# A change to a kernel

A Trainium2 kernel in raw Bass. Each change is traced through the code before it is run; then its result is given, and at the end why.

## The inputs

From the reference program:

~~~python
D_MODEL = 1024
BATCH = 1
SEQ = 512
DEPTH = 2
DEC_BATCH = 8
DEC_SEQ = 1
PAST_LEN = 1024
PAGE_SIZE = 128
SB_HEADS = 8
SB_HEAD_DIM = 64
D_SB = SB_HEADS * SB_HEAD_DIM
Q_BLOCK = 128
SB_BIAS_INIT = -7.0
POOL_WINDOWS = (2, 4, 8, 16)
N_POOL_GROUPS = len(POOL_WINDOWS)
D_POOL = D_MODEL // 2
POOL_GD = D_POOL // N_POOL_GROUPS
POOL_HIST = max(POOL_WINDOWS) - 1
D_CONV = D_MODEL
CONV_WIDTH = 31
CONV_HIST = CONV_WIDTH - 1
N_EXPERT_GROUPS = 4
EXPERTS_PER_GROUP = 4
N_EXPERTS = N_EXPERT_GROUPS * EXPERTS_PER_GROUP
TOP_K_IN_GROUP = 2
D_EXPERT = D_MODEL // 2
D_PLE = 256
N_AB_LAYERS = (DEPTH + 1) // 2
N_C_LAYERS = DEPTH // 2
EPS = 1e-6
kernel_name = 'stickbreak_pool_conformer_hmoe_decoder_step'
~~~

The reference program's inputs, by name, type and shape:

~~~text
x_prompt: float32 [1, 512, 1024]
x_sample: float32 [8, 1, 1024]
p_prompt: float32 [2, 1, 512, 256]
p_sample: float32 [2, 8, 1, 256]
cache_k: float32 [1, 80, 128, 8, 64]
cache_v: float32 [1, 80, 128, 8, 64]
state_pool: float32 [1, 8, 15, 512]
state_conv: float32 [1, 8, 30, 1024]
page_table: int32 [8, 8]
norm_mix: float32 [2, 1024]
norm_ffn: float32 [2, 1024]
norm_final: float32 [1024]
w_in_ab: float32 [1, 1024, 2048]
sb_bias: float32 [1, 8]
w_pool: float32 [1, 4, 128, 128]
pool_scale: float32 [1, 512]
w_out_ab: float32 [1, 1024, 1024]
w_in_c: float32 [1, 1024, 2048]
w_dw: float32 [1, 31, 1024]
b_dw: float32 [1, 1024]
ln_g_c: float32 [1, 1024]
ln_b_c: float32 [1, 1024]
w_out_c: float32 [1, 1024, 1024]
w_rg: float32 [2, 1024, 4]
b_rg: float32 [2, 4]
w_re: float32 [2, 1024, 16]
b_re: float32 [2, 16]
w_gate_e: float32 [2, 16, 1024, 512]
w_up_e: float32 [2, 16, 1024, 512]
w_down_e: float32 [2, 16, 512, 1024]
w_ple: float32 [2, 256, 1024]
w_ple_gate: float32 [2, 1024, 1024]
b_ple_gate: float32 [2, 1024]
g_ple_gate: float32 [2, 1024]
~~~

## The kernel

This version passes the check below. Parts that the changes do not touch are left out, as marked.

~~~python
from contextlib import ExitStack
import concourse.bass as bass
from concourse import mybir
ALU = mybir.AluOpType
ACT = mybir.ActivationFunctionType
F32 = mybir.dt.float32
R32 = mybir.dt.float32r
I32 = mybir.dt.int32
AX = mybir.AxisListType.X
P = 128
D = 1024
KT = D // P
TP, TS = 512, 8
T = TP + TS
HALF = T // 2
RT, NRT = 104, 5
SBH, DH = 8, 64
PAGES, PAGE = 8, 128
KEYS = 8
PIECES = 4
SUB = PAGE // KEYS
N_PHYS = 80
DPOOL, PW = 512, (2, 4, 8, 16)
HIST = 15
CW, CHIST = 31, 30
NG, NPG = 4, 4
NE = NG * NPG
F = 512
FT = F // P
DPLE = 256
EPS = 1e-6
CAP = 128
BLK = 5
EXTRA = (2 * T - 1) // CAP
UNUSED = float(1 << 20)
RING = 6
HU = 2048
# ... lines 38 to 44 stand in the diff
MULT = 1.0 / D
G_MIX, G_FFN, G_FIN, B_DW, LN_G, LN_B, B_PG, G_PG, P_SC = 0, 16, 32, 40, 48, 56, 64, 80, 96
N_PRM = 100
def unit_plan():
    units = [("w_in_ab", c) for c in (0, 1, 3, 2)]
    units += [("k", b) for b in range(TS)] + [("v", b) for b in range(TS)]
    units += [("w_out_ab", c) for c in range(2)]
    first_expert = []
    for layer in range(2):
        if layer:
            units += [("w_in_c", c) for c in (0, 2, 1, 3)] + [("w_out_c", c) for c in range(2)]
        first_expert.append(len(units))
        units += [("gate", layer, 0), ("up", layer, 0)]
        for e in range(1, NE):
            units += [("gate", layer, e), ("up", layer, e), ("down", layer, e - 1)]
        units += [("down", layer, NE - 1)]
        units += [("w_ple", layer), ("y", layer, 0), ("y", layer, 1), ("w_pg", layer, 0), ("w_pg", layer, 1)]
        units += [("gparts", layer, 0), ("glow", layer), ("gparts", layer, 1)]
    return units, first_expert
UNITS, FIRST_EXPERT = unit_plan()
UNIT = {u: n for n, u in enumerate(UNITS)}
SLOT = [n % RING for n in range(len(UNITS))]
# ... lines 67 to 76 left out
def dense_plan():
    order = [("x", i, "dve") for i in range(5)] + [("params", 0, "dve")]
    def norm(i):
        order.append(("norm", i, "act"))
    def moe(layer):
        order.append(("logits", layer, "act"))
        norm(1 if layer == 0 else 4)
        order.append(("turned", layer, "dve"))
        order.extend(("rows", (layer, i), "act") for i in range(NRT))
        order.append(("rank", layer, "dve"))
        order.append(("table", layer, "dve"))
        order.extend(("pT", (layer, i), "act") for i in range(2))
        for m in range(KT):
            order.append(("pvalue", (layer, m), "dve"))
            if m >= 4:
                order.append(("combine", (layer, m - 4), "dve"))
        order.append(("combine", (layer, 4), "dve"))
    def ple(layer):
        order.append(("pgate", (layer, 0), "dve"))
        norm(2 if layer == 0 else 5)
        order.extend(("pgate", (layer, m), "dve") for m in range(1, KT))
    norm(0)
    order += [("q", m, "act") for m in range(4)] + [("qrow", 0, "act")]
    order += [("k", m, "act") for m in range(4)] + [("krow", i, "act") for i in range(3)]
    order += [("u", m, "act") for m in range(4)] + [("srow", 0, "act"), ("urow", 0, "dve")]
    order += [("v", i, "act") for i in range(3)]
# ... lines 103 to 112 stand in the diff
        order += [("convp", m + 1, "act")] if m + 1 < KT else []
        order += [("conv", m, "act")]
    order += [("mean", 0, "act"), ("var", 0, "act")]
    order += [("woutc", m, "dve") for m in range(KT)]
    moe(1)
    ple(1)
    norm(6)
    order += [("y", i, "act") for i in range(5)]
    jobs, drains = {}, {"act": 0, "dve": 0}
    for n, (name, i, engine) in enumerate(order):
        drains[engine] += 1
        jobs[(name, i)] = (n, engine, drains[engine])
    return jobs
JOBS = dense_plan()
BY_NUMBER = sorted(JOBS.values())
def decoder_step(nc, a, out):
    with ExitStack() as ctx:
        def sb(name, shape, dt=F32):
            return ctx.enter_context(nc.sbuf_tensor(name, shape, dt))
        def sb_parts(name, shape):
            with nc.sbuf_tensor(name, shape, F32) as whole:
                pass
# ... lines 135 to 146 left out
        hT = sb("hT", [P, KT, T])
        xnT, xnT_r = sb_parts("xnT", [P, KT, T])
        slots = [sb_parts(f"ring{i}", [P, 4096]) for i in range(RING)]
        sq = sb("sq", [P, 2, 528])
        rms = sb("rms", [P, T])
        rstd = sb("rstd", [P, T])
        ident = sb("ident", [P, P])
        tri = sb("tri", [P, P])
        before = sb("before", [P, P])
        ones = sb("ones", [P, P])
        prm = sb("prm", [P, N_PRM])
# ... lines 158 to 173 left out
        after = sb("after", [P, P])
        fold = sb("fold", [P, NG + NE])
        arena, arena_r = sb_parts("arena", [P, 16100])
# ... lines 177 to 206 left out
        zs3 = [zs[:, 0, :], zs[:, 1, :], xnT[:, 4:KT, :].rearrange("p k t -> p (k t)")[:, 0:1280]]
# ... lines 208 to 278 left out
        ch_rows = shaped(arena[0:120, ar.at:ar.at + 2 * D], (2, D))
        diag = ar(PAIRS, P)
        csig = ar(2, T)
# ... lines 282 to 284 left out
        flat_x = xnT[:].rearrange("p k t -> p (k t)")
# ... lines 286 to 296 left out
        s_filled = sem("s_filled")
        s_drained = {"act": sem("s_drained_act"), "dve": sem("s_drained_dve")}
        s_dve = sem("s_dve")
# ... lines 300 to 303 left out
        s_xn = sem("s_xn")
# ... lines 305 to 343 left out
        s_cin, s_chs = sem("s_cin"), sem("s_chs")
        s_csig, s_cu = sem("s_csig"), sem("s_cu")
# ... lines 346 to 355 left out
        def fill_wait(pe, name, i):
            n = JOBS[(name, i)][0]
            if n >= 4:
                _, engine, count = BY_NUMBER[n - 4]
                pe.wait_ge(s_drained[engine], count)
            return slot(n)
        def drain_wait(eng, name, i):
            n = JOBS[(name, i)][0]
            eng.wait_ge(s_filled, n + 1)
            return slot(n)
# ... lines 366 to 375 left out
        def h_wait(eng, upd, k):
            if upd == "x":
                eng.wait_ge(s_drained["dve"], JOBS[("x", 4)][2])
            elif upd[:3] == "ple":
                eng.wait_ge(s_h, 8 * int(upd[3]) + k + 1)
            else:
                job = ("combine", (int(upd[3]), 4)) if upd[:3] == "moe" else (upd, k)
                eng.wait_ge(s_drained["dve"], JOBS[job][2])
# ... lines 384 to 389 left out
        def used_wait(eng, n):
# ... lines 391 to 400 left out
            else:
                last = {"w_in_ab": lambda c: ("qkvu"[c], 2 if c == 2 else 3), "w_out_ab": lambda c: ("wout", 4 * c + 3),
                        "w_in_c": lambda c: ("ca", 4 * (c % 2) + 3), "w_out_c": lambda c: ("woutc", 4 * c + 3),
# ... lines 404 to 517 left out
        def _(pool):
# ... lines 519 to 526 left out
            def link(ins):
                steps[0] += 1
                ins.then_inc(s_pool, 1)
                pool.wait_ge(s_pool, steps[0])
# ... lines 531 to 607 left out
            for layer in range(2):
# ... lines 609 to 689 left out
                if layer == 0:
                    pool.wait_ge(s_filled, JOBS[("combine", (layer, 4))][0] + 1)
                    hs = a["state_conv"][0].rearrange("(g b) r c -> g (b r) c", g=2)
                    for g in range(2):
                        pool.dma_start(ch_rows[:, g, :], hs[g]).then_inc(s_cin, 16)
                    h_wait(pool, "ple0", KT - 1)
# ... lines 696 to 709 left out
        def _(act):
            steps = [0]
            def link(ins):
                steps[0] += 1
                ins.then_inc(s_act, 1)
                act.wait_ge(s_act, steps[0])
            for name, row in (("norm_mix", G_MIX), ("norm_ffn", G_FFN), ("b_ple_gate", B_PG), ("g_ple_gate", G_PG)):
# ... lines 717 to 723 left out
            def copy_out(name, i, dst, src_of):
                s = drain_wait(act, name, i)
                nc.scalar.activation(dst, src_of(s), ACT.Copy).then_inc(s_drained["act"], 1)
            def halves(s):
                return s[:, :, 0:HALF]
            def square(q, k, src):
                if k >= 2:
                    act.wait_ge(s_sqadd, 8 * q + k - 1)
                nc.scalar.activation(sq[:, k % 2, 0:T], src[:, k, :], ACT.Square).then_inc(s_sq, 1)
            def norm(i, upd, squared=0):
                for k in range(squared, KT):
                    h_wait(act, upd, k)
                    square(i + (i > 3), k, hT)
                s = drain_wait(act, "norm", i)
                nc.scalar.activation(rms[:].rearrange("p (a b) -> p a b", a=2), halves(s), ACT.Sqrt,
                                     bias=eps[:], scale=MULT).then_inc(s_drained["act"], 1)
            act.wait_ge(s_const, 1)
            norm(0, "x")
            two = lambda t: t.rearrange("p (a b) -> p a b", a=2)
            for m in range(4):
                copy_out("q", m, two(qT[:, m, :]), halves)
            copy_out("qrow", 0, q_row[:, 0, :], lambda s: s[0:TS, 0, :])
            for m in range(4):
                copy_out("k", m, two(kT[:, m, :]), halves)
# ... lines 748 to 750 left out
            for m in range(4):
                copy_out("u", m, two(up[:, m, PAD:PAD + T]), halves)
# ... lines 753 to 758 left out
            act.wait_ge(s_pooled, 1)
            act.wait_ge(s_kout, 64)
            z = ps_flat[:, 0:1280]
            def weights(h):
                act.wait_ge(s_dd, h + 1)
                nc.scalar.activation(zs3[h % 3], zs3[h % 3], ACT.Exp).then_inc(s_we, 1)
            for h in range(SBH):
                zb, eb = zs3[h % 3], ex[:, h % 2, :]
                act.wait_ge(s_zf, h + 1)
                if h >= 3:
                    act.wait_ge(s_pv, h - 2)
                nc.scalar.activation(zb, z, ACT.Identity, bias=sbb[:, h:h + 1], scale=DH ** -0.5).then_inc(s_zs, 1)
                act.wait_ge(s_ab, h + 1)
                link(nc.scalar.activation(eb, eb, ACT.Exp))
                nc.scalar.activation(eb, eb, ACT.Ln, bias=one[:], scale=1.0).then_inc(s_ln, 1)
                if h:
                    weights(h - 1)
                if h == 0:
                    act.wait_ge(s_za, 1)
                    link(nc.scalar.activation(flat(zl), flat(zl), ACT.Exp))
                    nc.scalar.activation(flat(zl), flat(zl), ACT.Ln, bias=one[:], scale=1.0).then_inc(s_zw, 1)
                if h == 1:
                    act.wait_ge(s_za, 2)
# ... lines 782 to 787 stand in the diff
                for k in range(KT):
                    h_wait(act, upd, k)
                    square(i + (i > 3), k, hT)
                    nc.scalar.activation(hg[:, k, :], hT[:, k, :], ACT.Copy,
                                         scale=prm[:, G_FFN + 8 * layer + k:G_FFN + 8 * layer + k + 1]).then_inc(s_hg, 1)
                copy_out("logits", layer, two(lparts), halves)
                norm(i, upd, squared=KT)
                act.wait_ge(s_rtok, layer + 1)
                for i in range(NRT):
                    s = drain_wait(act, "rows", (layer, i))
                    par = i % 2
                    seen = (3 if par == 0 else 2) * layer + i // 2
                    if seen:
                        act.wait_ge(s_xr[par], 16 * seen)
                    nc.scalar.activation(xr[:, par, :].rearrange("p (a b) -> p a b", a=2), s[0:RT, :, :],
                                         ACT.Copy, scale=rs[:, 21, i:i + 1]).then_inc(s_drained["act"], 1)
                    act.wait_ge(s_drained["act"], JOBS[("rows", (layer, i))][2])
                    act.dma_start(x_rows[layer][i * RT:(i + 1) * RT, :], xr[:, par, :]).then_inc(s_xr[par], 16)
                for n in range(2):
                    act.wait_ge(s_ri, 2 * layer + n + 1)
                    v = rs[:, 0, :] if n == 0 else rs[:, 1, 0:NRT]
                    nc.scalar.activation(v, v, ACT.Exp).then_inc(s_ro, 1)
                u0 = FIRST_EXPERT[layer]
                def high_part(hu0, j, free=True):
# ... lines 812 to 817 left out
                    nc.scalar.activation(high[hu0 % 4], unit(n)[:, at:at + HU], ACT.Copy).then_inc(s_hi, 1)
                def turn_tokens(e, base=NE * layer):
                    act.wait_ge(s_xtf, base + e + 1)
                    nc.scalar.activation(xgT_r, ps[:, 6:8, :].rearrange("p a (k c) -> p (a k) c", c=CAP),
                                         ACT.Copy).then_inc(s_xt, 1)
                def result(e, par, j, base=NE * layer):
# ... lines 824 to 826 left out
                    nc.scalar.activation(yo[:, par, :].rearrange("p (a b) -> p a b", a=2), ps[:, 2:4, :], ACT.Copy
                                         ).then_inc(s_y, 1)
                def expert_step(e0, j, last=False, base=NE * layer):
# ... lines 830 to 846 left out
                    nc.scalar.activation(hidT_r, ps[:, 4, :].rearrange("p (k c) -> p k c", c=CAP),
                                         ACT.Copy).then_inc(s_ht, 1)
# ... lines 849 to 868 left out
                with act.If(more > 0):
                    with act.Fori(0, EXTRA) as n:
                        column = act.value_load(extra[0:1, 0, bass.ds(n, 1)], min_val=0, max_val=NE * BLK - 1)
                        with act.If(column > 0):
                            act.wait_ge(o["xtf"], n + 1)
                            nc.scalar.activation(xgT, ps[:, 6:8, :].rearrange("p a (k c) -> p (a k) c", c=CAP),
                                                 ACT.Copy).then_inc(o["xt"], 1)
# ... lines 876 to 878 left out
                            nc.scalar.activation(hidT, ps[:, 4, :].rearrange("p (k c) -> p k c", c=CAP),
                                                 ACT.Copy).then_inc(o["ht"], 1)
                s = drain_wait(act, "pT", (layer, 0))
                nc.scalar.activation(pT[:, :, 0:TP], s, ACT.Copy).then_inc(s_drained["act"], 1)
                s = drain_wait(act, "pT", (layer, 1))
                nc.scalar.activation(pT[:, :, TP:T], s[:, 0, 0:16].rearrange("p (k c) -> p k c", k=2),
                                     ACT.Copy).then_inc(s_drained["act"], 1)
                def gate_high(q):
# ... lines 887 to 892 left out
                    nc.scalar.activation(hi, w, ACT.Copy).then_inc(s_whi, 1)
# ... lines 894 to 896 left out
                for i in range(4):
                    act.wait_ge(s_yg[i], 32 * (layer + 1))
                    nc.scalar.activation(y0[:, i * D:(i + 1) * D], y0[:, i * D:(i + 1) * D], ACT.Copy,
                                         scale=w128[:, 0, i:i + 1]).then_inc(s_ya, 1)
                act.wait_ge(s_yg[4], 16 * (layer + 1))
                nc.scalar.activation(y8[:, 0, :], y8[:, 0, :], ACT.Copy, scale=w8[:, 0:1]).then_inc(s_ya, 1)
                for k in range(KT):
                    h_wait(act, f"moe{layer}", k)
                    nc.scalar.activation(gx_hi[:, k, :], hT[:, k, 0:TP], ACT.Copy,
                                         scale=prm[:, G_PG + 8 * layer + k:G_PG + 8 * layer + k + 1]).then_inc(s_xhi, 1)
                    if k in (1, 2):
                        square(2 if layer == 0 else 6, k - 1, hT)
                for k in range(2, KT):
                    square(2 if layer == 0 else 6, k, hT)
                gate_high(1)
                act.wait_ge(s_gpf, 2 * layer + 1)
                s = slot(JOBS[("pgate", (layer, 0))][0])
                nc.scalar.activation(part, s[:, 1, :], ACT.Copy).then_inc(s_gpart, 1)
                norm(2 if layer == 0 else 5, f"moe{layer}", squared=KT)
                for m in range(KT):
                    if m == 4:
                        act.wait_ge(s_gpf, 2 * layer + 2)
                        s = slot(JOBS[("pgate", (layer, 4))][0])
                        nc.scalar.activation(part, s[:, 1, :], ACT.Copy).then_inc(s_gpart, 1)
                    act.wait_ge(s_drained["dve"], JOBS[("pgate", (layer, m))][2])
                    nc.scalar.activation(sig[:, m % 2, :], sig[:, m % 2, :], ACT.Sigmoid,
                                         bias=prm[:, B_PG + 8 * layer + m:B_PG + 8 * layer + m + 1]
                                         ).then_inc(s_gsig, 1)
                    if m in (1, 3):
                        gate_high(m // 2 + 2)
# ... lines 927 to 940 stand in the diff
                def pair_weights(m):
                    k = m - CONV_DVE
                    for r in range(PAIRS):
                        if k:
                            act.wait_ge(s_dused, PAIRS * (k - 1) + r + 1)
                        nc.scalar.activation(diag[:, r, 0:64], fold64, ACT.Copy, scale=wdw[:, m, 2 * r:2 * r + 1])
                        if r < PAIRS - 1:
                            nc.scalar.activation(diag[:, r, 64:P], fold64, ACT.Copy,
                                                 scale=wdw[:, m, 2 * r + 1:2 * r + 2]).then_inc(s_diag, 1)
                        else:
                            nc.scalar.activation(diag[:, r, 64:P], fold64, ACT.Copy, scale=0.0)
                            nc.scalar.activation(dlast[:, k, :], ident[:], ACT.Copy,
                                                 scale=wdw[:, m, CW - 1:CW]).then_inc(s_diag, 1)
                def pair_sums(m):
                    copy_out("convp", m, pairs[m % 2], lambda s: s)
                def folded(m):
                    s = drain_wait(act, "conv", m)
                    nc.scalar.activation(acc[:, m, 0:TP], s[:, 0, :], ACT.Identity,
                                         bias=prm[:, B_DW + m:B_DW + m + 1], scale=1.0).then_inc(s_drained["act"], 1)
                pair_weights(CONV_DVE)
                for m in range(CONV_DVE, KT):
                    if m + 1 < KT:
# ... lines 963 to 967 left out
                s = drain_wait(act, "mean", 0)
                nc.scalar.activation(two(rms[:]), halves(s), ACT.Copy, scale=MULT).then_inc(s_drained["act"], 1)
                for k in range(KT):
                    act.wait_ge(s_xc, k + 1)
                    square(4, k, acc)
                s = drain_wait(act, "var", 0)
                nc.scalar.activation(two(rms[:]), halves(s), ACT.Sqrt, bias=eps[:], scale=MULT).then_inc(s_drained["act"], 1)
                for k in range(KT):
                    act.wait_ge(s_lnx, k + 1)
                    nc.scalar.activation(xnT[:, k, :], acc[:, k, :], ACT.Silu, bias=prm[:, LN_B + k:LN_B + k + 1],
                                         scale=prm[:, LN_G + k:LN_G + k + 1]).then_inc(s_silu, 1)
            norm(6, "ple1", squared=KT - 2)
# ... lines 980 to 985 left out
        def _(dve):
            steps = [0]
            v = nc.vector
            def link(ins):
                steps[0] += 1
                ins.then_inc(s_dve, 1)
                dve.wait_ge(s_dve, steps[0])
            def halves(s):
                return s[:, :, 0:HALF]
            def two(t):
                return t.rearrange("p (a b) -> p a b", a=2)
            def add_square(q, k):
                if k:
                    dve.wait_ge(s_sq, 8 * q + k + 1)
                    if k >= 2:
                        dve.wait_ge(s_sqadd, 8 * q + k)
                    v.tensor_tensor(rstd[:], sq[:, 0, 0:T] if k == 1 else rstd[:], sq[:, k % 2, 0:T], ALU.add
                                    ).then_inc(s_sqadd, 2 if k == 1 else 1)
            def norm(i, upd, gain, added=0):
                for k in range(added, KT):
                    add_square(i + (i > 3), k)
                dve.wait_ge(s_drained["act"], JOBS[("norm", i)][2])
                link(v.reciprocal(rstd[:], rms[:]))
                for k in range(KT):
                    h_wait(dve, upd, k)
                    v.scalar_tensor_tensor(xnT[:, k, :], hT[:, k, :], prm[:, gain + k:gain + k + 1], rstd[:],
                                           ALU.mult, ALU.mult).then_inc(s_xn, 1)
# ... lines 1013 to 1017 left out
            for i in range(4):
                s = drain_wait(dve, "x", i)
                v.tensor_copy(hT[:, 2 * i:2 * i + 2, 0:TP], s).then_inc(s_drained["dve"], 1)
            s = drain_wait(dve, "x", 4)
            v.tensor_copy(hT[:, :, TP:T], s[:, 0, 0:KT * TS].rearrange("p (k c) -> p k c", k=KT)
                          ).then_inc(s_drained["dve"], 1)
            s = drain_wait(dve, "params", 0)
            v.tensor_copy(prm[:], s[:, 1, 0:N_PRM])
# ... lines 1026 to 1030 left out
            link(v.reciprocal(cfix[:], cfix[:]))
# ... lines 1032 to 1034 left out
            norm(0, "x", G_MIX)
# ... lines 1036 to 1045 left out
            def pool_group(g, w):
# ... lines 1047 to 1056 left out
                link(v.tensor_reduce(rstd[:, 8 * g:8 * g + 8], hist[:, g, :, HIST + 1 - w:], AX, ALU.add))
                link(v.scalar_tensor_tensor(up[:, g, PAD + TP:PAD + T], rstd[:, 8 * g:8 * g + 8], 1.0 / w,
# ... lines 1059 to 1061 left out
            s = drain_wait(dve, "urow", 0)
# ... lines 1063 to 1115 left out
            def attend_out(p):
                dve.wait_ge(s_pv, 2 * p + 2)
                v.tensor_copy(xnT[:, p, 0:TP], ps[:, 6, :]).then_inc(s_ot, 1)
# ... lines 1119 to 1137 left out
            for j in range(4):
                v.tensor_copy(xnT[0:64, j, TP:T], own[0:64, j, :, 2 * j])
                ins = v.tensor_copy(xnT[64:P, j, TP:T], own[64:P, j, :, 2 * j + 1])
            ins.then_inc(s_own, 1)
            for m in range(4):
                s = drain_wait(dve, "poolproj", m)
                v.tensor_scalar(two(xnT[:, 4 + m, :]), halves(s), prm[:, P_SC + m:P_SC + m + 1], None, ALU.mult
                                ).then_inc(s_drained["dve"], 1)
            def add_to_h(name, i, m):
                s = drain_wait(dve, name, i)
                v.tensor_tensor(two(hT[:, m, :]), two(hT[:, m, :]), halves(s), ALU.add).then_inc(s_drained["dve"], 1)
            def router_weights(layer):
                dve.wait_ge(s_rin, 64 * (layer + 1))
                link(v.memset(wrg, 0.0))
                gains = prm[:, G_FFN + 8 * layer:G_FFN + 8 * layer + KT]
                v.tensor_tensor(wrg[:, :, 0:20], wr, gains.unsqueeze(2).broadcast_to([P, KT, 20]), ALU.mult
                                ).then_inc(s_wrg, 1)
            for m in range(KT):
                add_to_h("wout", m, m)
                if m:
                    add_square(1, m - 1)
                if m == 4:
                    router_weights(0)
            add_square(1, KT - 1)
            for layer in range(2):
                dve.wait_ge(s_rc, layer + 1)
                b4 = lambda t: t.unsqueeze(2).broadcast_to([RT, NRT, 4])
                s = drain_wait(dve, "turned", layer)
                raw = s[0:RT, 0, 0:NRT * 21].rearrange("p (i c) -> p i c", c=21)
                link(v.reciprocal(rs[:, 21, 0:NRT], raw[:, :, 20]))
# ... lines 1168 to 1199 left out
                s = drain_wait(dve, "rank", layer)
# ... lines 1201 to 1223 left out
                link(v.reciprocal(r5(18), r5(18)))
                link(v.tensor_scalar(r5(19), rs[:, 1, 0:NRT], 1.0, None, ALU.add))
                link(v.reciprocal(r5(19), r5(19)))
                link(v.tensor_tensor(wts[:, 0, :], r5(18), r5(19), ALU.mult))
                link(v.tensor_tensor(wts[:, 1, :], wts[:, 0, :], rs[:, 1, 0:NRT], ALU.mult))
                s = drain_wait(dve, "table", layer)
# ... lines 1230 to 1323 left out
                def gate_low_tokens(k):
                    dve.wait_ge(s_xhi, KT * layer + k + 1)
                    v.scalar_tensor_tensor(gate_low(layer)[:, k, :], hT[:, k, 0:TP],
                                           prm[:, G_PG + 8 * layer + k:G_PG + 8 * layer + k + 1],
                                           gx_hi[:, k, :].bitcast(F32), ALU.mult, ALU.subtract).then_inc(s_xn, 1)
                def gated(m):
# ... lines 1330 to 1332 left out
                    v.tensor_tensor(hT[:, m, :], hT[:, m, :], gv[:, m % 2, :], ALU.add).then_inc(s_h, 1)
                def add_block(i):
                    s = drain_wait(dve, "combine", (layer, i))
                    n = P if i < 4 else TS
                    h = hT[:, :, i * P:i * P + n]
# ... lines 1338 to 1340 left out
                for m in range(KT):
                    s = drain_wait(dve, "pvalue", (layer, m))
                    v.tensor_copy(two(gvp[:, m, :]), halves(s)).then_inc(s_drained["dve"], 1)
# ... lines 1344 to 1348 left out
                        add_block(m - 4)
                add_block(4)
                for k in range(KT):
                    gate_low_tokens(k)
                v.tensor_tensor(xs[:, :, 0:TS], hT[:, :, TP:T], prm[:, G_PG + 8 * layer:G_PG + 8 * layer + KT].unsqueeze(2)
                                .broadcast_to([P, KT, TS]), ALU.mult).then_inc(s_xs, 1)
                for k in range(1, KT):
                    add_square(2 if layer == 0 else 6, k)
                gate_low_half(1)
                dve.wait_ge(s_drained["act"], JOBS[("norm", 2 if layer == 0 else 5)][2])
                link(v.reciprocal(rgate, rms[:]))
                for m in range(KT):
                    s = drain_wait(dve, "pgate", (layer, m))
                    v.tensor_tensor(sig[:, m % 2, :], s.rearrange("p a b -> p (a b)")[:, 0:T], rgate, ALU.mult
                                    ).then_inc(s_drained["dve"], 1)
                    if m:
                        gated(m - 1)
                    if m in (2, 3):
                        gate_low_half(m)
                    if m >= 4:
                        add_square(3 if layer == 0 else 7, m - 4)
                gated(KT - 1)
# ... lines 1371 to 1378 stand in the diff
                        ins = v.tensor_copy(c3[:, :, 0:CHIST],
                                            s[:, k // 2, 240 * (k % 2):240 * (k % 2) + 240].rearrange(
                                                "p (b r) -> p b r", b=TS))
                    ins.then_inc(s_drained["dve"], 1)
                dve.wait_ge(s_cuz, 1)
                def taps(first, last):
                    for n in range(first, last):
                        m, c = n // CW, n % CW
                        x, tap, y = cu[:, m, c:c + TP], wdw[:, m, c:c + 1], acc[:, m, 0:TP]
                        if c == 0:
                            link(v.tensor_scalar(y, x, tap, prm[:, B_DW + m:B_DW + m + 1], ALU.mult, ALU.add))
                        else:
                            link(v.scalar_tensor_tensor(y, x, tap, y, ALU.mult, ALU.add))
                        if c == CW - 1:
                            dve.sem_inc(s_acc, 1)
                def sample_sums(m):
                    link(v.tensor_tensor(cprod.rearrange("p (b r) -> p b r", b=TS),
                                         chs[:, m, :].rearrange("p (b r) -> p b r", b=TS),
                                         wdw[:, m, :].unsqueeze(1).broadcast_to([P, TS, CW]), ALU.mult))
# ... lines 1398 to 1405 stand in the diff
                    c3 = chs[:, m, :].rearrange("p (b r) -> p b r", b=TS)
                    v.tensor_tensor(c3[:, :, CHIST], csig[:, m % 2, TP:T], s[:, 1, TP - HALF:HALF], ALU.mult
# ... lines 1408 to 1416 stand in the diff
                    v.tensor_tensor(acc[:, k, :], acc[:, k, :], rms[:], ALU.subtract).then_inc(s_xc, 1)
                dve.wait_ge(s_drained["act"], JOBS[("var", 0)][2])
                link(v.reciprocal(rstd[:], rms[:]))
                for k in range(KT):
                    v.tensor_tensor(acc[:, k, :], acc[:, k, :], rstd[:], ALU.mult).then_inc(s_lnx, 1)
                for m in range(KT):
                    add_to_h("woutc", m, m)
                    if m:
                        add_square(5, m - 1)
                    if m == 4:
                        router_weights(1)
                add_square(5, KT - 1)
            norm(6, "ple1", G_FIN, added=KT - 3)
        @block.tensor
        def _(pe):
            mm = nc.tensor.matmul
            def tr(dst, src, n):
                return nc.tensor.transpose(dst, src, ident[0:n, 0:n])
            def filled(ins):
                ins.then_inc(s_filled, 1)
            xn_seen = [0]
            def xn_wait(k):
                pe.wait_ge(s_xn, 8 * xn_seen[0] + k + 1)
            sq_seen = [0]
            def square_sums(name, i):
                s = fill_wait(pe, name, i)
                pe.wait_ge(s_sqadd, 8 * (sq_seen[0] + 1))
                for half in range(2):
                    ins = mm(s[:, half, 0:HALF], ones[:], rstd[:, half * HALF:(half + 1) * HALF], start=True, stop=True)
                filled(ins)
                sq_seen[0] += 1
            def channels(name, i, w, n, src=xnT, wait=None):
                s = fill_wait(pe, name, i)
# ... lines 1450 to 1455 left out
                filled(ins)
            pe.wait_ge(s_const, 1)
            for i in range(4):
                pe.wait_ge(*((s_in, 16) if i < 2 else (s_rest, 32)))
                s = fill_wait(pe, "x", i)
                for k in range(2):
                    for t in range(4):
                        ins = tr(s[:, k, t * P:(t + 1) * P], x_tok[:, t, (2 * i + k) * P:(2 * i + k + 1) * P], P)
                filled(ins)
            s = fill_wait(pe, "x", 4)
            for k in range(KT):
                ins = tr(s[:, 0, k * TS:(k + 1) * TS], x_smp[:, k * P:(k + 1) * P], TS)
            filled(ins)
            s = fill_wait(pe, "params", 0)
            pe.wait_ge(s_in2, 16 * 12)
            tr(s[:, 1, 0:N_PRM], prm_rows, N_PRM)
            for k in range(KT):
                ins = tr(s[:, 1, 128 + k * CW:128 + (k + 1) * CW], dw_rows[:, k * P:(k + 1) * P], CW)
            filled(ins)
            square_sums("norm", 0)
# ... lines 1476 to 1481 left out
            s = fill_wait(pe, "qrow", 0)
            pe.wait_ge(s_drained["act"], JOBS[("q", 3)][2])
            for m in range(4):
                ins = tr(s[0:TS, 0, m * P:(m + 1) * P], qT[:, m, TP:T], P)
            filled(ins)
            project("k", 1)
            for i in range(3):
                s = fill_wait(pe, "krow", i)
                if not i:
                    pe.wait_ge(s_drained["act"], JOBS[("k", 3)][2])
                for b in range(2 if i < 2 else 1):
                    t = 2 * i + b
                    rows = P if t < 4 else TS
                    for m in range(4):
                        ins = tr(s[0:rows, b, m * P:(m + 1) * P], kT[:, m, t * P:t * P + rows], P)
                filled(ins)
            project("u", 3)
            s = fill_wait(pe, "srow", 0)
            pe.wait_ge(s_drained["act"], JOBS[("u", 3)][2])
            for m in range(4):
                ins = tr(s[0:TS, 0, m * P:(m + 1) * P], up[:, m, PAD + TP:PAD + T], P)
            filled(ins)
            s = fill_wait(pe, "urow", 0)
            pe.wait_ge(s_hist, 16)
            for m in range(4):
                tr(s[0:HIST, 0, m * P:(m + 1) * P], up[:, m, PAD + TP - HIST:PAD + TP], P)
                ins = tr(s[:, 1, m * 120:(m + 1) * 120], hist_rows[:, m * P:(m + 1) * P], 120)
            filled(ins)
            n = UNIT[("w_in_ab", 2)]
            unit_wait(pe, n)
            for i in range(3):
                s = fill_wait(pe, "v", i)
                for b in range(2 if i < 2 else 1):
                    t = 2 * i + b
                    rows = P if t < 4 else TS
                    for k in range(KT):
                        ins = mm(s[0:rows, b, :], xnT[:, k, t * P:t * P + rows], w_view(n)[:, k, :],
                                 start=(k == 0), stop=(k == KT - 1))
                filled(ins)
# ... lines 1521 to 1533 left out
            def sticks(h):
# ... lines 1535 to 1540 left out
                for kb in range(4):
                    for src in range(kb, 4):
                        off = (src - kb) * P
                        width = TP - src * P
                        ins = mm(ps_flat[:, c0 + at[kb] + off:c0 + at[kb] + off + width],
# ... lines 1546 to 1607 left out
            for layer in range(2):
                s = fill_wait(pe, "logits", layer)
                pe.wait_ge(s_wrg, layer + 1)
                for first in (0, 4):
                    h_wait(pe, "wout" if layer == 0 else "woutc", first + 3)
                    for half in range(2):
                        for k in range(first, first + 4):
                            g = 32 * (k % 4)
                            ins = mm(s[g:g + 32, half, 0:HALF], wrg[:, k, :], hT[:, k, half * HALF:(half + 1) * HALF],
                                     start=(first == 0), stop=(first == 4))
                filled(ins)
                square_sums("norm", 1 if layer == 0 else 4)
                s = fill_wait(pe, "turned", layer)
# ... lines 1621 to 1623 left out
                pe.wait_ge(s_drained["act"], JOBS[("norm", 1 if layer == 0 else 4)][2])
                for i in range(NRT):
                    ins = mm(s[0:RT, 0, i * 21 + 20:i * 21 + 21], rms[:, i * RT:(i + 1) * RT], ident[:, 0:1],
                             start=True, stop=True)
                filled(ins)
                for i in range(NRT):
                    s = fill_wait(pe, "rows", (layer, i))
                    pe.wait_ge(s_hg, KT * (layer + 1))
                    for k in range(KT):
                        ins = tr(s[0:RT, k // 4, (k % 4) * P:(k % 4 + 1) * P], hg[:, k, i * RT:(i + 1) * RT], P)
                    filled(ins)
                s = fill_wait(pe, "rank", layer)
# ... lines 1636 to 1641 left out
                filled(ins)
                s = fill_wait(pe, "table", layer)
# ... lines 1644 to 1646 left out
                filled(mm(s[0:1, 1, 0:1], ones[0:RT, 0:1], rs[:, 17, 0:1], start=True, stop=True))
                all_drained(pe, "table", layer)
                u0 = FIRST_EXPERT[layer]
                def turn_tokens(e, par, j, base=NE * layer):
# ... lines 1651 to 1653 left out
                    for k in range(KT):
                        ins = tr(ps[:, 6 + k // 4, (k % 4) * P:(k % 4 + 1) * P], xg[:, par, k * P:(k + 1) * P], P)
# ... lines 1656 to 1673 left out
                def turn_hidden(e, base=NE * layer):
# ... lines 1675 to 1677 left out
                    for k in range(FT):
                        ins = tr(ps[:, 4, k * P:(k + 1) * P], hid[:, k * P:(k + 1) * P], P)
# ... lines 1680 to 1716 left out
                with pe.If(more > 0):
# ... lines 1718 to 1720 left out
                    with pe.Fori(0, EXTRA) as n:
                        column = pe.value_load(extra[0:1, 0, bass.ds(n, 1)], min_val=0, max_val=NE * BLK - 1)
                        with pe.If(column > 0):
                            pe.wait_ge(o["xg"], 16 * n + 16)
                            for k in range(KT):
                                ins = tr(ps[:, 6 + k // 4, (k % 4) * P:(k % 4 + 1) * P], xg[:, 0, k * P:(k + 1) * P], P)
# ... lines 1727 to 1735 left out
                            for k in range(FT):
                                ins = tr(ps[:, 4, k * P:(k + 1) * P], hid[:, k * P:(k + 1) * P], P)
# ... lines 1738 to 1748 left out
                s = fill_wait(pe, "pT", (layer, 0))
                pe.wait_ge(s_pin[0], 16 * (layer + 1))
                for k in range(2):
                    for t in range(4):
                        ins = tr(s[:, k, t * P:(t + 1) * P], p_tok[:, t, k * P:(k + 1) * P], P)
                filled(ins)
                s = fill_wait(pe, "pT", (layer, 1))
                pe.wait_ge(s_pin[1], 16 * (layer + 1))
                for k in range(2):
                    ins = tr(s[:, 0, k * TS:(k + 1) * TS], p_smp[:, k * P:(k + 1) * P], TS)
                filled(ins)
# ... lines 1760 to 1763 left out
                def turn_rows(i):
                    s = fill_wait(pe, "combine", (layer, i))
                    pe.wait_ge(s_yc, NRT * layer + i + 1)
                    for d in range(KT):
                        if i < 4:
                            ins = tr(s[:, d // 4, (d % 4) * P:(d % 4 + 1) * P], y0[:, i * D + d * P:i * D + (d + 1) * P], P)
                        else:
                            ins = tr(s[:, 0, d * TS:(d + 1) * TS], y8[:, 0, d * P:(d + 1) * P], TS)
                    filled(ins)
# ... lines 1773 to 1777 left out
                def gate_products(m):
                    s = fill_wait(pe, "pgate", (layer, m))
# ... lines 1780 to 1788 left out
                    return s
                def gate_samples(s, c):
                    n = UNIT[("w_pg", layer, c)]
                    unit_wait(pe, n)
                    pe.wait_ge(s_xs, layer + 1)
                    for k in range(KT):
                        g = 32 * (k % 4)
                        ins = mm(s[g:g + 32, 1, :], xs[:, k, :], w_view(n)[:, k, :], start=(k < 4), stop=(k >= 4))
                    ins.then_inc(s_gpf, 1)
                def fold_samples(s, m):
                    pe.wait_ge(s_gpart, 2 * layer + m // 4 + 1)
                    filled(mm(s[:, 1, 0:TS], part[:, (m % 4) * P:(m % 4 + 1) * P], fold[:, 0:TS], start=True, stop=True))
                for c in range(2):
                    first = gate_products(4 * c)
                    gate_samples(first, c)
                    second = gate_products(4 * c + 1)
                    fold_samples(first, 4 * c)
                    if not c:
                        square_sums("norm", 2 if layer == 0 else 5)
                    fold_samples(second, 4 * c + 1)
                    for m in (4 * c + 2, 4 * c + 3):
                        fold_samples(gate_products(m), m)
# ... lines 1811 to 1832 stand in the diff
                for k in range(KT):
                    ins = tr(s[0:CHIST, k // 4, (k % 4) * P:(k % 4 + 1) * P], cu[:, k, TP:TP + CPAD], P)
                filled(ins)
                s = fill_wait(pe, "csrow", 0)
                for k in range(KT):
                    c3 = chs[:, k, :].rearrange("p (b r) -> p b r", b=TS)
                    ins = tr(s[0:TS, k // 4, (k % 4) * P:(k % 4 + 1) * P], c3[:, :, CHIST], P)
                filled(ins)
                def pair_products(m):
                    k = m - CONV_DVE
                    s = fill_wait(pe, "convp", m)
                    for r in range(PAIRS):
                        pe.wait_ge(s_diag, PAIRS * k + r + 1)
                        width = TP if r < PAIRS - 1 else TP - 1
                        for i in range(2):
                            rows = slice(64 * i, 64 * i + 64)
                            ins = mm(s[:, i, 0:width], diag[rows, r, :], cu[rows, m, 2 * r + 1:2 * r + 1 + width],
                                     start=(r == 0), stop=(r == PAIRS - 1))
                        ins.then_inc(s_dused, 1)
                    pe.wait_ge(s_dused, PAIRS * (k + 1))
                    pe.sem_inc(s_filled, 1)
                def fold_pairs(m):
                    s = fill_wait(pe, "conv", m)
# ... lines 1856 to 1861 left out
                    filled(mm(s[:, 0, 0:1], dlast[:, m - CONV_DVE, :], cu[:, m, CPAD:CPAD + 1], start=False, stop=True,
# ... lines 1863 to 1868 left out
                s = fill_wait(pe, "mean", 0)
# ... lines 1870 to 1878 left out
                filled(ins)
                s = fill_wait(pe, "var", 0)
# ... lines 1881 to 1895 left out
            square_sums("norm", 6)
            for i in range(5):
                s = fill_wait(pe, "y", i)
                rows = P if i < 4 else TS
                for k in range(KT):
                    xn_wait(k)
                    ins = tr(s[0:rows, k // 4, (k % 4) * P:(k % 4 + 1) * P], xnT[:, k, i * P:i * P + rows], P)
                filled(ins)
# ... lines 1904 to 1927 left out
~~~

## The check

Each version is built for the chip and then run in the instruction-level simulator with its race detector on. The run must end, and the outputs must be finite and agree with the reference within bounds. A version can fail by a data race, a semaphore race, a deadlock, NaN or inf, wrong values, a read of memory that it has not written, or a refusal by the build. The simulator fills memory that was never written with NaN and refuses most reads of bytes that still belong to an earlier tile.

## Change 1, to the kernel above

~~~diff
--- before.py
+++ after.py
@@ -38,7 +38,7 @@
 NHU = 6 * NE
 PAD = 16
 CPAD = 30
-EARLY = 15
+EARLY = 13
 PAIRS = 16
 CONV_DVE = 5
 GATHERS = 3
@@ -103,10 +103,13 @@
     order += [("poolproj", m, "dve") for m in range(4)] + [("wout", m, "dve") for m in range(KT)]
     moe(0)
     ple(0)
-    norm(3)
-    order += [("chist", i, "dve") for i in range(2)]
     for m in range(KT):
-        order += [("cg", m, "act"), ("ca", m, "dve")]
+        order.append(("cg", m, "dve"))
+        if not m:
+            norm(3)
+        order.append(("ca", m, "dve"))
+        if not m:
+            order += [("chist", i, "dve") for i in range(2)]
     order += [("crow", 0, "act"), ("csrow", 0, "act")]
     order += [("convp", CONV_DVE, "act")]
     for m in range(CONV_DVE, KT):
@@ -782,6 +785,9 @@
                     nc.scalar.activation(flat(zz), flat(zz), ACT.Exp).then_inc(s_zw, 1)
             weights(SBH - 1)
             act.wait_ge(s_vout, 32)
+            def mixed(k):
+                nc.scalar.activation(xnT[:, k, :], hT[:, k, :], ACT.Copy,
+                                     scale=prm[:, G_MIX + 8 + k:G_MIX + 9 + k]).then_inc(s_xn, 1)
             for layer in range(2):
                 upd, i = ("wout", 1) if layer == 0 else ("woutc", 4)
                 act.wait_ge(s_rc, layer + 1)
@@ -927,14 +933,18 @@
                     if m >= 2:
                         h_wait(act, f"ple{layer}", m - 2)
                         square(3 if layer == 0 else 7, m - 2, hT)
+                        if not layer:
+                            mixed(m - 2)
                 if layer:
                     break
-                norm(3, "ple0", squared=KT - 2)
+                for k in range(KT - 2, KT):
+                    h_wait(act, "ple0", k)
+                    square(3, k, hT)
+                    mixed(k)
+                norm(3, "ple0", squared=KT)
                 for m in range(KT):
-                    s = drain_wait(act, "cg", m)
-                    if m >= 2:
-                        act.wait_ge(s_cu, m - 1)
-                    nc.scalar.activation(two(csig[:, m % 2, :]), halves(s), ACT.Sigmoid).then_inc(s_drained["act"], 1)
+                    act.wait_ge(s_drained["dve"], JOBS[("cg", m)][2])
+                    nc.scalar.activation(csig[:, m % 2, :], csig[:, m % 2, :], ACT.Sigmoid).then_inc(s_csig, 1)
                 copy_out("crow", 0, two(c_row), lambda s: s[0:CHIST, :, :])
                 copy_out("csrow", 0, two(cs_row), lambda s: s[0:TS, :, :])
                 act.wait_ge(s_fold, 1)
@@ -1371,8 +1381,11 @@
                 add_square(3 if layer == 0 else 7, KT - 4)
                 if layer:
                     break
-                norm(3, "ple0", G_MIX + 8, added=KT - 3)
-                for i in range(2):
+                for k in range(KT - 3, KT):
+                    add_square(3, k)
+                dve.wait_ge(s_drained["act"], JOBS[("norm", 3)][2])
+                link(v.reciprocal(rstd[:], rms[:]))
+                def history(i):
                     s = drain_wait(dve, "chist", i)
                     for k in range(4):
                         c3 = chs[:, 4 * i + k, :].rearrange("p (b r) -> p b r", b=TS)
@@ -1398,8 +1411,14 @@
                     link(v.tensor_reduce(acc[:, m, TP:T], cprod.rearrange("p (b r) -> p b r", b=TS), AX, ALU.add))
                     link(v.tensor_scalar(acc[:, m, TP:T], acc[:, m, TP:T], prm[:, B_DW + m:B_DW + m + 1], None, ALU.add))
                 for m in range(KT):
+                    s = drain_wait(dve, "cg", m)
+                    v.tensor_tensor(two(csig[:, m % 2, :]), halves(s), two(rstd[:]), ALU.mult
+                                    ).then_inc(s_drained["dve"], 1)
+                    if m:
+                        sample_sums(m - 1)
+                    dve.wait_ge(s_csig, m + 1)
+                    link(v.tensor_tensor(csig[:, m % 2, :], csig[:, m % 2, :], rstd[:], ALU.mult))
                     s = drain_wait(dve, "ca", m)
-                    dve.wait_ge(s_drained["act"], JOBS[("cg", m)][2])
                     link(v.tensor_tensor(cu[:, m, CPAD:CPAD + HALF], csig[:, m % 2, 0:HALF], s[:, 0, 0:HALF], ALU.mult))
                     link(v.tensor_tensor(cu[:, m, CPAD + HALF:CPAD + TP], csig[:, m % 2, HALF:TP],
                                          s[:, 1, 0:TP - HALF], ALU.mult))
@@ -1408,9 +1427,12 @@
                                     ).then_inc(s_drained["dve"], 1)
                     dve.wait_ge(s_drained["dve"], JOBS[("ca", m)][2])
                     dve.sem_inc(s_cu, 1)
-                    if m:
+                    if not m:
+                        for i in range(2):
+                            history(i)
+                    else:
                         taps(EARLY * (m - 1), EARLY * m)
-                    sample_sums(m)
+                sample_sums(KT - 1)
                 taps(EARLY * (KT - 1), CONV_DVE * CW)
                 dve.wait_ge(s_drained["act"], JOBS[("mean", 0)][2])
                 for k in range(KT):
@@ -1811,22 +1833,26 @@
                 xn_seen[0] += 1
                 if layer:
                     break
-                square_sums("norm", 3)
-                pe.wait_ge(s_cin, 32)
-                for i in range(2):
-                    s = fill_wait(pe, "chist", i)
-                    for k in range(4):
-                        for g in range(2):
-                            off = 240 * (k % 2) + 120 * g
-                            ins = tr(s[:, k // 2, off:off + 120], ch_rows[:, g, (4 * i + k) * P:(4 * i + k + 1) * P], 120)
-                    filled(ins)
                 for m in range(KT):
                     na, ng = UNIT[("w_in_c", m // 4)], UNIT[("w_in_c", 2 + m // 4)]
                     unit_wait(pe, ng)
                     cols = slice((m % 4) * P, (m % 4 + 1) * P)
                     channels("cg", m, w_view(ng)[:, :, cols], KT, wait=xn_wait)
+                    if not m:
+                        square_sums("norm", 3)
                     unit_wait(pe, na)
                     channels("ca", m, w_view(na)[:, :, cols], KT)
+                    if m:
+                        continue
+                    pe.wait_ge(s_cin, 32)
+                    for i in range(2):
+                        s = fill_wait(pe, "chist", i)
+                        for k in range(4):
+                            for g in range(2):
+                                off = 240 * (k % 2) + 120 * g
+                                ins = tr(s[:, k // 2, off:off + 120],
+                                         ch_rows[:, g, (4 * i + k) * P:(4 * i + k + 1) * P], 120)
+                        filled(ins)
                 xn_seen[0] += 1
                 pe.wait_ge(s_cu, KT)
                 s = fill_wait(pe, "crow", 0)
~~~

### Trace

1. Hunks in order.
 - `EARLY` goes from 15 to 13.
 - Job order: `cg` drains on dve. The order becomes cg0, norm3, ca0, chist0, chist1, cg1, ca1 and so on.
 - ACT gains `mixed(k)`, which writes `xnT[:, k, :]` from `hT` with a gain and increments `s_xn`.
 - ACT calls `mixed` inside the layer 0 gate loop and before norm 3. Its sigmoid is now in place on `csig`, with `s_csig`.
 - DVE drops the norm 3 products and keeps the reciprocal. `history(i)` becomes a function.
 - DVE loop: it drains cg with `rstd`, runs `sample_sums(m-1)`, waits on `s_csig`, multiplies by `rstd`, then does the ca products. `history` runs after ca0.
 - PE moves `square_sums("norm", 3)` behind cg0, and the chist transposes behind ca0.

2. Arithmetic. `cg` is now W(g·h). The DVE scales it by 1/rms, ACT takes the sigmoid, and the DVE multiplies by 1/rms again for the unscaled `ca`. This gives sigmoid(g·rstd)·rstd·a, equal to the old value. Columns TP:T take the same path through `csig[:, m % 2, TP:T]`. `rstd` is rebuilt by `link(v.reciprocal(rstd[:], rms[:]))` after norm 3 and the printed loop does not rewrite it. Values hold.

3. Do the PSUM slots deadlock? `fill_wait` needs job n-4.
 - cg0 needs pgate4, norm3 needs pgate5, ca0 needs pgate6 and chist0 needs pgate7.
 - chist1 needs cg0, cg1 needs norm3, ca1 needs ca0, cg2 needs chist0, ca2 needs chist1 and cg3 needs cg1.
 - DVE drains cg0 only after norm3 drains. PE fills norm3 right after filling cg0, and norm3 needs only `s_sqadd`, which the `add_square(3, 5..7)` calls supply.
 - chist1 needs the cg0 drain, which does not need chist1. No cycle.
 - DVE drain order in code is cg0, ca0, chist0, chist1, cg1, ca1, equal to the counts in `JOBS`.

4. `s_xn` now has two incrementing engines. Norm 0 gives 8, the layer 0 gate tokens reach 16, and `mixed` reaches 24. `mixed(0)` waits for `s_h` of `gated(0)`. That lies behind the DVE's eight gate-token increments and behind pgate 0, so PE has passed the waits up to 16. The cg waits 17..24 can be met only by ACT's increments. Layer 1's DVE increments come after PE has finished cg. Closed by the h wait.

5. `mixed` writes `xnT`. At m = 2 ACT writes `xnT[:, 0, :]` while PE may still run `gate_products` up to m = 7. Whether those products read `xnT` depends on `gate_low(layer)` and on the views after `flat_x`, which are left out. Before the change, the DVE wrote `xnT` only after norm 3, whose `square_sums` followed every gate product. That ordering is now lost. The question stays open on hidden lines.

6. `csig` handshake, m = 0: DVE writes half 0 and drains cg0. ACT waits for that count, applies the sigmoid and increments `s_csig` to 1. DVE waits for 1, then multiplies under `link`. At m = 2 DVE rewrites half 0, and its reads at m = 0 are covered by `dve.wait_ge(s_drained["dve"], JOBS[("ca", m)][2])`. At m = 7, `s_csig` reaches 8. Clean.

7. `ch_rows` shares arena columns with `diag`: 2·1024 = 2048 and PAIRS·P = 2048. ACT writes `diag` in `pair_weights(5)` after `crow` and `csrow`. PE fills those after `pe.wait_ge(s_cu, KT)`, behind the chist transposes. Closed.

8. `taps` with EARLY 13: m = 1 runs taps 0..12, m = 4 runs 39..51, m = 7 runs 78..90, and the rest run to 155. Tap 90 uses channel 2, whose `cu` is complete by iteration 2. The range is covered without a gap.

9. `chs`: who writes it before `sample_sums`? At m = 0 the ca step writes column CHIST of channel 0 and then waits for the ca0 count. After that, `history(0)` and `history(1)` each issue four `tensor_copy` into `c3[:, :, 0:CHIST]`, and only the last of each increments `s_drained`. At m = 1 the DVE issues these steps:
 - `drain_wait(dve, "cg", 1)`, a wait on `s_filled`;
 - the csig product, with an increment and no wait;
 - `sample_sums(0)`, whose first instruction reads all of `chs[:, 0, :]`.
 Is there a wait that covers the history copies?

10. The test of step 9.
 - The last DVE wait on its own completion is the ca0 count, one below chist0's count.
 - `s_filled` for chist1 implies only that cg0 was drained. `s_filled` for cg1 implies that norm3 was drained by ACT. Neither depends on a chist drain. PE's cg2 fill is the first to need chist0.
 - The `s_csig` wait and the `link` come after `sample_sums(0)`.
 - So the copies into channel 0 and the read of them are ordered by queue position alone.
 - Formerly history preceded the whole loop, and the ca0 count lay above both chist counts, so the ca0 wait before `sample_sums(0)` covered the copies. Moving history below that wait removed the cover.

11. Does queue order suffice? The Trainium skill, VectorE page, states that the DRAIN does not make a same-engine read after write safe. It also measures that one intervening DVE operation hides the stale read on silicon. Eight operations separate the channel 0 copy from its read, so values would probably be right. The race detector asks for an ordering, though, and this kernel pays for one everywhere: every tap is under `link`, and `add_square` waits for its own `s_sqadd` although another DVE operation often lies between. `h_wait(dve, "x", k)` also waits on the DVE's own counter.

12. Space and legality: the diff allocates nothing. `csig` products have one PSUM input and one SBUF input starting at partition 0. The ACT copy with a pointer scale uses a legal form.

13. Weighing. Deadlock, counts, values and slots hold. The unordered `history` to `sample_sums(0)` pair exists on every schedule. The early `xnT` writes of step 5 would, if they fault, be of the same class. The expectation is a reported race on `chs` between DVE copies and the first `sample_sums`. The remaining chance rests on a detector that accepts in-order DVE operations with others between.

Verdict before the run: it fails with a data race (chance of passing: 23 in 100).

### Result

The version failed with a data race.

~~~text
RaceCondition: Single-core race (core 0)
READ(arena) without proper synchronization with prior op WRITE(arena) which is DVE instruction #492, but this READ is only synchronized with DVE instructions through #491.
Prior Instruction I-3213 : DVE TensorCopy wait:S[s_filled]>=78 out=[dt.float32@arena_set+4336:[[16100, 128], [31, 8], [1, 30]]] in=[dt.float32@ps_set+1024:[[4096, 128], [1, 240]]] 
Current Instruction I-3224 : DVE TensorTensor out=[dt.float32@arena_set+15616:[[16100, 128], [1, 248]]] in=[dt.float32@arena_set+4336:[[16100, 128], [1, 248]], dt.float32@wdw_set:[[248, 128], [0, 8], [1, 31]]] op=AluOpType.mult  update:S[s_dve]++1
~~~

## Trying a fix

Step 10 found it: the prior `TensorCopy`, DVE instruction #492, is `history(0)` writing channel 0 at `arena_set+4336`. The current `TensorTensor` is `sample_sums(0)`, covered only through #491. A repair must wait for `chist` 1's drain; directly after both `history` calls covers every channel.

~~~diff
--- before.py
+++ after.py
@@ -1431,4 +1431,5 @@
                         for i in range(2):
                             history(i)
+                        dve.wait_ge(s_drained["dve"], JOBS[("chist", 1)][2])
                     else:
                         taps(EARLY * (m - 1), EARLY * m)
~~~

The wait covers all eight copies before `sample_sums(0)`. `chist` 1 needs only the drained `cg` 0 slot and `s_cin`, and its own increment is queued ahead of the wait, so no cycle arises and no count changes. The report came after the `mixed` writes of step 5 had fed `cg` 0, which makes a race there less likely. A later fault on hidden lines remains the main risk. Chance of passing: 85 in 100.

The patched version passed the check.

The run confirms that the wait after both `history` calls clears the report and that no deadlock follows; the patched version was not run on a chip. The patch cures the fault. It also holds the `cg` 1 product until the copies are done, which the fault does not ask for; the same wait just before the first `sample_sums(m - 1)` would also do. "A repair must wait for `chist` 1's drain" is too strict: `sample_sums(0)` reads channel 0, which `chist` 0's drain covers, and the loop's wait for the `ca` 1 count, above `chist` 1's, comes before any read of channels 4 to 7. "needs only" is false: PE also issues that fill behind `ca` 0 and `chist` 0, already filled by then.

## Why change 1 failed

The message decides it: DVE queue order is not synchronization. Before the change, both history drains came ahead of the first `ca` drain on the DVE, so the loop's own wait protected these lines. The Trainium skill, VectorE page, agrees on the need for a semaphore but measured that one intervening DVE operation removes the stale read, so a chip would likely read right values (not run).

The trace in hindsight. The verdict before the run was right, and steps 9 and 10 decided it.

Step 12 is false: "`csig` products have one PSUM input and one SBUF input". The second product, `csig` times `rstd`, has two SBUF inputs. Step 8 is false in "the rest run to 155": `CONV_DVE * CW` is 155, exclusive, so the last tap is 154.

Step 5 rested on left-out lines. Its early `xnT` writes also stand in the patched version, which raised no race in the simulator. Step 13 left open whether the detector accepts spaced DVE operations. It does not.

To carry over. When a block of VectorE writes moves below a completion wait, or its reader is hoisted, look for a wait before the first read (or, for a VectorE reader, an explicit drain) that counts a compute instruction's increment at or after those writes; a `sem_inc` counts only behind such a wait or an explicit drain. A wait on another engine's fill counts only if that fill itself waited, directly or through a chain, for such an increment.
